# A change to a kernel

A Trainium2 kernel in raw Bass. Each change is traced through the code before it is run; then its result is given, and at the end why.

## The inputs

From the reference program:

~~~python
D_MODEL = 1024
BATCH = 1
SEQ = 512
DEPTH = 2
CHUNK = 64
MEM_LEN = 256
EPS = 1e-6
NEG_INF = -1e30
A_Q_HEADS = 8
A_KV_HEADS = 2
A_HEAD_DIM = 64
A_WINDOW = 128
A_WIN_CHUNKS = A_WINDOW // CHUNK
A_WIDTH = A_Q_HEADS * A_HEAD_DIM
B_HEADS = 4
B_KEY_DIM = 128
B_VAL_DIM = 128
B_WIDTH = B_HEADS * B_VAL_DIM
ROT_BASE = 10000.0
C_WIDTH = D_MODEL
C_CONV = 3
X_HEADS = 4
X_HEAD_DIM = D_MODEL // X_HEADS
EVEN_SPLITS = (A_WIDTH,
               A_KV_HEADS * A_HEAD_DIM,
               A_KV_HEADS * A_HEAD_DIM,
               A_WIDTH,
               B_HEADS * B_KEY_DIM,
               B_HEADS * B_KEY_DIM,
               B_WIDTH,
               B_WIDTH)
EVEN_IN = sum(EVEN_SPLITS)
EVEN_SPLIT_POINTS = tuple(int(p) for p in np.cumsum(EVEN_SPLITS)[:-1])
MIX_WIDTH = A_WIDTH + B_WIDTH
ODD_IN = 4 * C_WIDTH
N_EVEN = (DEPTH + 1) // 2
N_ODD = DEPTH // 2
DEPTH_2 = 1
POOL_WINDOWS = (2, 4, 8, 16)
POOL_GROUPS = 4
POOL_GROUP_DIM = D_MODEL // 8
MLA_HEADS = 8
def setup_inputs(seed=0):
    out = dict(first_inputs(seed))
    for name, value in second_inputs(seed + 1).items():
        if name != "x":
            out[name + "_2"] = value
    return out
def setup_inputs(seed=0):
    import zlib
    import numpy as np
    out = dict(_drawn_inputs(seed))
    spreads = {}
    factors = {'e_norm': 3.01,
     'e_sink': 64.0,
     'o_norm': 2.917,
     'o_conv_b': 3.846,
     'c_norm': 8.0,
     'c_mem_norm': 8.0,
     'gate_b_2': 6.28,
     'q_norm_g_2': 5.214,
     'kv_norm_g_2': 5.827,
     'mem_norm_g_2': 8.0,
     'b_router_group_2': 64.0,
     'b_router_expert_2': 31.384,
     'pool_scale_2': 8.0,
     'ffn_norm_g_2': 4.813}
    for name, (base, spread) in spreads.items():
        noise = np.random.default_rng([zlib.crc32(name.encode()), seed]).standard_normal(out[name].shape)
        drawn = base * np.exp(spread * noise) if base else spread * noise
        out[name] = __import__('jax').numpy.asarray(drawn.astype(out[name].dtype))
    for name, factor in factors.items():
        out[name] = (out[name] * factor).astype(out[name].dtype)
    return out
~~~

## The kernel

This version passes the check below. Parts that the changes do not touch are left out, as marked.

~~~python
from contextlib import ExitStack
import numpy as np
import concourse.bass as bass
from concourse import mybir
F32 = mybir.dt.float32
F32R = mybir.dt.float32r
I32 = mybir.dt.int32
U32 = mybir.dt.uint32
ALU = mybir.AluOpType
ACT = mybir.ActivationFunctionType
AX = mybir.AxisListType
P = 128
T = 512
TT = T // P
D = 1024
# ... lines 16 to 22 left out
BANKS = 4
# ... lines 24 to 40 left out
STREAM = [
# ... lines 42 to 48 left out
    ("o1", 8, 8, "each"),
    ("kvd", 2, 2, "each"), ("kr", 1, 1, "each"), ("qd", 3, 3, "each"),
    ("uv0", 1, 4, "each"), ("uk0", 1, 4, "each"), ("uq0", 3, 8, "turned"),
    ("uv1", 1, 4, "each"), ("uk1", 1, 4, "each"), ("uq1", 3, 9, "turned"),
    ("pool", 4, 4, "each"), ("br_mla", 16, 16, "each"),
    ("k2", 4, 4, "each"), ("v2", 4, 2, "last"), ("pool_w", 1, 4, "each"),
# ... lines 55 to 61 stand in the diff
    UNIT0[_name], ACC0[_name] = _u, _a
    for _i in range(_n):
        if _name in ("g_pool", "g_mem"):
            _done = _a + 4 * (_i // 3) + (1, 2, 4)[_i % 3]
        else:
            _done = _a + (_accs * (_i + 1) // _n if _ends == "each" else _accs)
        if _ends == "turned":
            RELEASE.append(("full", _a + (5, 6, 4)[_i]))
        elif _ends == "each" or _i == _n - 1:
            RELEASE.append(("full", _done))
# ... lines 72 to 77 left out
LAID_OUT = ["e_aq", "e_ak", "e_bq", "e_bk", "e_av", "e_bv", "e_ag", "e_bg", "e_out", "k0", "v0a", "v0b", "q0", "o0",
            "conv", "o_out", "k1", "v1a", "v1b", "q1", "o1", "qd", "kvd", "kr", "uv0", "uk0", "uq0", "uv1", "uk1", "uq1",
            "br_mla", "pool", "k2", "v2", "pool_w", "g_pool", "xq", "g_mem", "w_out"]
_units = {_name: _n for _name, _n, _, _ in STREAM}
_units["kr"] = 2
# ... lines 83 to 91 left out
def build(nc, stream, x_in, mem_in, mem2_in, vectors, tables, decay, window, causal, pool_edge, positions, ident_in,
          router_w, router_b, iota_in, slot_in, before_in, w_gu, w_dn, out):
    ctx = ExitStack()
    with ctx:
        def sb(name, shape, dt=F32):
            return ctx.enter_context(nc.sbuf_tensor(name, shape, dt))
        def sem(name):
            return ctx.enter_context(nc.semaphore(name))
# ... lines 100 to 104 left out
        U = sb("U", [P, KT, T])
# ... lines 106 to 109 left out
        sq = sb("sq", [P, 2, T])
# ... lines 111 to 116 left out
        rck = sb("rck", [P, 4])
# ... lines 118 to 145 left out
        G = ps("G", [P, BANKS, T])
        S = ps("S", [P, 2, T])
# ... lines 148 to 165 left out
        full = sem("acc_full")
        evac = sem("acc_evacuated")
# ... lines 168 to 188 left out
        dve_order = sem("dve_order")
# ... lines 190 to 201 left out
        decay_land = sem("decay_landed")
        mla_land = sem("mla_tables_landed")
        edge_land = sem("edge_landed")
        pos_land = sem("positions_landed")
        consts = sem("consts")
        fm_root = sem("first_root")
# ... lines 208 to 213 stand in the diff
        raw_up = sem("rows_copied")
        rt_in = sem("router_input")
        rt_full = sem("router_full")
        rt_d = sem("router_arg")
        rt_e = sem("router_exp")
        tm_hi = sem("by_token_high")
# ... lines 220 to 296 left out
        ret_root, ret_rinv = [A(3072, T), sq[:, 1, :]], A(3584, T)
# ... lines 298 to 304 left out
        RBq, RBk = A(0, T), A(512, T)
        krope = A(1024, 2, T)
        cos2, sin2 = A(2048, T), A(2560, T)
        cosq, sinq = A(3072, T), A(3584, T)
        rope_pos, rope_cos, rope_sin, rope_ang, rope_turns = A(9216, T), A(9216, T), A(9728, T), A(10240, T), A(10752, T)
        kr_part = A(9216, 2, T)
# ... lines 311 to 313 left out
        qrope = A(4992, 2, T)
        vh = A(6016, 4, T)
        mP, mPT = A(8064, 2, T), A(9088, 4, T)
        qn, kn = U[:, 0:4, :], U[:, 4:8, :]
# ... lines 318 to 342 left out
        before = A(10624, P)
# ... lines 344 to 393 left out
        def _(sp):
# ... lines 395 to 417 left out
            sp.wait_ge(full, ACC0["w_out"] + KT)
# ... lines 419 to 458 left out
        def _(pool):
            nc.gpsimd.memset(ones[:, :], 1.0).then_inc(consts, 1)
            nc.gpsimd.memset(eps[:, :], EPS).then_inc(consts, 1)
            def lows(first, last):
                with pool.Fori(first // RING, last // RING) as r:
                    for s in range(RING):
                        pool.wait_ge(high, r * RING + (s + 1))
                        nc.gpsimd.tensor_tensor(lo_ring[:, s, :], w_ring[:, s, :], hi_ring[:, s, :],
                                                ALU.subtract).then_inc(low, 1)
# ... lines 468 to 482 left out
        def _(act):
            act.wait_ge(consts, 2)
            state = {"high": 0}
            def highs_through(n):
                while state["high"] <= min(n, LOADED_PADDED - 1):
                    m = state["high"]
                    act.wait_ge(landed[m % RING], 16 * (m // RING + 1))
                    if m >= RING:
                        kind, value = RELEASE[m - RING]
                        act.wait_ge(full if kind == "full" else used, value)
                    nc.scalar.activation(hi_ring[:, m % RING, :], w_ring[:, m % RING, :], ACT.Copy).then_inc(high, 1)
# ... lines 494 to 496 left out
            def norm_tile(name, f, src, gain, dst, ready):
# ... lines 498 to 503 left out
                nc.scalar.activation(sq[:, (base + f) % 2, 0:w], src, ACT.Square).then_inc(xsq, 1)
                if split:
                    nc.scalar.activation(dst, src, ACT.Identity, scale=gain).then_inc(xhi, 1)
# ... lines 507 to 520 left out
                if sink:
                    i = nc.scalar.activation(esnk[:, at(u), 0:heads], snk[:, at(u), 0:heads], ACT.Exp)
                i.then_inc(s_exp, 1)
            def copy_t(u, dst, width, shape=None):
                act.wait_ge(t_full, u + 1)
                src = TR[:, 0:width]
# ... lines 527 to 532 stand in the diff
            def gate(acc, g, logits, result, func, bias=0.0):
                act.wait_ge(evac, acc + 1)
                nc.scalar.activation(result[:, g % 2, :], logits[:, g % 2, :], func, bias=bias).then_inc(gate_done, 1)
            nc.scalar.activation(first_use[:, :], eps[:, :], ACT.Square)
            highs_through(0)
            act.wait_ge(vec_land, 16)
# ... lines 539 to 542 left out
            for f in range(KT):
                if f >= 2:
                    act.wait_ge(ssq, f - 1)
                nc.scalar.activation(sq[:, f % 2, :], X[:, f, :], ACT.Square).then_inc(xsq, 1)
# ... lines 547 to 581 left out
            for h in range(4):
# ... lines 583 to 595 left out
                nc.scalar.activation(sq[:, 0, :], ret_o(h), ACT.Square).then_inc(rsq, 1)
# ... lines 597 to 609 left out
            def residual(stage, norm, gain, split=True):
                for f in range(KT):
                    unit_done(stage, f)
                    norm_tile(norm, f, X[:, f, :], V(gain, f) if gain else None, xa_hi[:, f, :],
                              (evac, ACC0[stage] + f + 1))
# ... lines 615 to 651 left out
            for i, (dst, arg) in enumerate(((cos2, rope_cos), (sin2, rope_sin))):
                act.wait_ge(rope_f, i + 1)
                nc.scalar.activation(dst, arg, ACT.Sin).then_inc(rope_s, 1)
            i, tile0 = NB["fm"][0], NB["fm"][1]
            for f in range(KT):
                unit_done("o1", f)
                act.wait_ge(evac, ACC0["o1"] + f + 1)
# ... lines 659 to 663 left out
                nc.scalar.activation(sq[:, 0, :], X[:, f, :], ACT.Square).then_inc(xsq, 1)
                act.wait_ge(ssq, tile0 + 2 * f)
                nc.scalar.activation(sq[:, 1, :], X[:, f, :], ACT.Square, scale=V("final1", f)).then_inc(xsq, 1)
            unit_done("kvd", 0)
            act.wait_ge(col_full, i + 1)
            nc.scalar.activation(root[:, :], O[:, 0:4], ACT.Sqrt, bias=eps[:, :], scale=1.0 / D).then_inc(fm_root, 1)
            act.wait_ge(fm_mid, 1)
            nc.scalar.activation(root[:, :], fm_ss[:, :], ACT.Sqrt, bias=eps[:, :], scale=1.0 / D).then_inc(col_root, 1)
            unit_done("kvd", 1)
            for j in range(2):
# ... lines 674 to 679 stand in the diff
                if j:
                    unit_done("qd", j)
                norm_tile("qd", j, U[:, j, :], V("q_norm", j), lat_hi[:, j, :], (evac, ACC0["qd"] + j + 1))
            base = SU["mla"]
            unit_done("uv0", 0)
# ... lines 685 to 690 stand in the diff
                for u in range(3):
                    one(16 * half + u)
                for u in range(16 * half, 16 * half + 16):
                    t = u % TT
                    copy_t(base + u, mPT[:, 0:t + 1, t * P:(t + 1) * P], P * (t + 1), True)
                    if u % 16 in (0, 2):
                        unit_done(f"uq{half}", 1 + u % 16 // 2)
# ... lines 698 to 726 left out
            for g in range(4):
                high_of((evac, ACC0["pool_w"] + g + 1), p_y32[:, g % 2, :], yb_hi[:, 4 + g, :])
            def merged_high(f):
                high_of((y_ready, YB["merged"] + f + 1), U[:, f, :], xa_hi[:, f, :])
            def branch(stage, g0, bias, last=False):
                for f in range(0, KT, 2):
# ... lines 733 to 735 left out
                    if last and f == KT - 2:
                        act.wait_ge(full, ACC0[stage] + 2 * f + 2)
# ... lines 738 to 767 left out
            def raw_rows(f):
                act.wait_ge(tr_full, f + 1)
                src = row_bank(f).rearrange("p (t n) -> p t n", t=TT)
                nc.scalar.activation(ex_raw[:, :, f * P:(f + 1) * P], src, ACT.Copy).then_inc(raw_up, 1)
            for f in range(KT):
                unit_done("w_out", f)
                norm_tile("ffn", f, X[:, f, :], None, None, (evac, ACC0["w_out"] + f + 1))
                if f == 5:
                    act.wait_ge(rk_land, 32)
                    for dst, src in ((before_r, before), (ones_r, ones[:, :])):
                        nc.scalar.activation(dst, src, ACT.Copy).then_inc(rk_tab, 1)
# ... lines 779 to 785 left out
            for t in range(TT):
                nc.scalar.activation(tok_hi[:, t, :], ex_raw[:, t, :], ACT.Copy, scale=rc[:, t:t + 1]).then_inc(tm_hi, 1)
            for t in range(TT):
                nc.scalar.activation(row32[t], ex_raw[:, t, :], ACT.Copy, scale=rc[:, t:t + 1]).then_inc(row_up, 1)
# ... lines 790 to 793 left out
            def gathered(it):
                for b in range(2):
                    act.wait_ge(ga_full, it * 4 + (b + 1))
                    nc.scalar.activation(xg[:, 2 * b:2 * b + 2, :], G[:, b, :].rearrange("p (a b) -> p a b", b=2 * P),
                                         ACT.Copy).then_inc(xg_a, 1)
            def quad(it, more=True):
# ... lines 800 to 802 left out
                def hidden_t(p):
                    act.wait_ge(ht_full, it * 2 + (p + 1))
                    nc.scalar.activation(hid_t[p], pair_bank[p][:, 0:2 * P], ACT.Copy).then_inc(ht_ready, 1)
                def result(c):
                    act.wait_ge(dn_full, it * 4 + (c + 1))
                    nc.scalar.activation(ys_hi[:, c, :], G[:, c, :], ACT.Copy,
# ... lines 809 to 826 left out
            def final(again, added):
                i, base = NB["f2"][0], NB["f2"][1] - 1 + again * SUMMED
                for f in range(KT):
# ... lines 830 to 834 left out
                    nc.scalar.activation(sq[:, f % 2, :], X[:, f, :], ACT.Square).then_inc(xsq, 1)
# ... lines 836 to 851 left out
        def _(dve):
# ... lines 853 to 855 left out
            def note(ins):
                ins.then_inc(dve_order, 1)
                state["n"] += 1
            def settle():
                dve.wait_ge(dve_order, state["n"])
            def do(ins):
                note(ins)
                settle()
            def norm_tile(name, f, src, gain, hi, lo):
                i, base, sbase, n, w, split = NB[name]
                if split:
                    dve.wait_ge(xhi, sbase + f + 1)
                    nc.vector.scalar_tensor_tensor(lo, src, gain, hi, ALU.mult, ALU.subtract).then_inc(xlo, 1)
                dve.wait_ge(xsq, base + f + 1)
                if f == 0:
                    if i:
                        dve.wait_ge(col_full, i)
                    nc.vector.tensor_copy(sumsq[:, 0:w], sq[:, (base + f) % 2, 0:w]).then_inc(ssq, 1)
                else:
                    dve.wait_ge(ssq, base + f)
                    nc.vector.tensor_tensor(sumsq[:, 0:w], sumsq[:, 0:w], sq[:, (base + f) % 2, 0:w],
                                            ALU.add).then_inc(ssq, 1)
            def norm_cols(name, dst):
                i, _, _, n, w, _ = NB[name]
                dve.wait_ge(col_root, i + 1)
                do(nc.vector.reciprocal(dst[:, 0:w // P], root[:, 0:w // P]))
                for t in range(w // P):
                    ins = nc.vector.tensor_scalar(sq[:, 0, t * P:(t + 1) * P], ident[:, :], dst[:, t:t + 1], None,
                                                  ALU.mult)
                    if t < w // P - 1:
                        note(ins)
                ins.then_inc(diag, 1)
            def norm_bc(name, dst):
                i, w = BC[name], NB[name][4]
                dve.wait_ge(bc_full, i + 1)
                nc.vector.tensor_copy(dst[:, 0:w], TR[:, 0:w]).then_inc(rb_ready, 1)
# ... lines 892 to 895 left out
            def take(a):
                dve.wait_ge(full, a + 1)
            def scaled(a, dst, by, w=T, done=1):
                take(a)
                nc.vector.tensor_tensor(dst, G[:, a % BANKS, 0:w], by, ALU.mult).then_inc(evac, done)
            def by_token(a, dst, col):
                take(a)
                nc.vector.tensor_scalar(dst, G[:, a % BANKS, 0:T], col, None, ALU.mult).then_inc(evac, 1)
            def rotate_pair(a, heads, cos, sin):
                take(a + 1)
                pA, pB = G[:, a % BANKS, :], G[:, (a + 1) % BANKS, :]
                for i, (bank, table) in enumerate(((pA, cos), (pB, sin), (pA, sin))):
                    note(nc.vector.tensor_tensor(rot4[:, i, :], bank, table, ALU.mult))
                nc.vector.tensor_tensor(rot4[:, 3, :], pB, cos, ALU.mult).then_inc(evac, 2)
                settle()
                dve.wait_ge(evac, a + 2)
                for e in range(2):
                    r = slice(64 * e, 64 * e + 64)
# ... lines 914 to 930 stand in the diff
                s = score(u, 0, heads * width).rearrange("p (h w) -> p h w", h=heads)
                if mask is None:
                    do(nc.vector.tensor_reduce(mx[:, at(u), 0:heads], s, AX.X, ALU.max))
                else:
                    low = NEG
                    if mask_at:
                        do(nc.vector.tensor_reduce(mx[:, at(u), 1:2], score(u, 0, mask_at), AX.X, ALU.max))
                        low = mx[:, at(u), 1:2]
                    part = score(u, mask_at, width)
                    do(nc.vector.tensor_tensor_reduce(part, part, mask, 1.0, low, ALU.add, ALU.max,
# ... lines 941 to 943 left out
            def negative_maxima(u, width, scale, mask, sink):
                dve.wait_ge(s_full, u + 1)
                for h in range(2):
                    part = score(u, h * width, (h + 1) * width)
                    note(nc.vector.tensor_tensor_reduce(part, part, mask, -scale, nsink[:, sink + h:sink + h + 1],
                                                        ALU.add, ALU.min, nb[:, at(u), h:h + 1]))
                settle()
                nc.vector.tensor_tensor(snk[:, at(u), 0:2], nb[:, at(u), 0:2], nsink[:, sink:sink + 2],
                                        ALU.subtract).then_inc(s_max, 1)
            def normalise(u, heads, width, probs, sink=False):
# ... lines 954 to 958 left out
                for h in range(heads):
                    part = prob(probs, u, h * width, (h + 1) * width)
                    ins = nc.vector.tensor_scalar(part, part, rcp[:, at(u), h:h + 1], None, ALU.mult)
                    if h < heads - 1:
                        note(ins)
                ins.then_inc(s_norm, 1)
            yl = {"high": 0, "low": 0}
            def low_of(src, hi, lo, signal):
                yl["high"] += 1
                dve.wait_ge(y_high, yl["high"])
                nc.vector.tensor_tensor(lo, src, hi, ALU.subtract).then_inc(signal, 1)
# ... lines 970 to 974 left out
            for f in range(KT):
                dve.wait_ge(xhi, f + 1)
                nc.vector.scalar_tensor_tensor(xa_lo[:, f, :], X[:, f, :], V("e_norm", f), xa_hi[:, f, :], ALU.mult,
                                               ALU.subtract).then_inc(xlo, 1)
            for f in range(KT):
                dve.wait_ge(xsq, f + 1)
                if f == 0:
                    nc.vector.tensor_copy(sumsq[:, :], sq[:, 0, :]).then_inc(ssq, 1)
                else:
                    dve.wait_ge(ssq, f)
                    nc.vector.tensor_tensor(sumsq[:, :], sumsq[:, :], sq[:, f % 2, :], ALU.add).then_inc(ssq, 1)
            dve.wait_ge(boot, 64)
            norm_end("e", rc, RB)
            note(nc.vector.tensor_tensor(cosT, cosT, RB[:, :], ALU.mult))
            do(nc.vector.tensor_tensor(sinT, sinT, RB[:, :], ALU.mult))
            for j in range(4):
                scaled(ACC0["e_aq"] + j, aq[:, j, :], RB[:, :])
# ... lines 992 to 994 left out
            note(nc.vector.tensor_tensor(ak[0:64, 0, :], G[0:64, a % BANKS, :], RB[0:64, :], ALU.mult))
            nc.vector.tensor_tensor(ak[64:P, 1, :], G[64:P, a % BANKS, :], RB[64:P, :], ALU.mult).then_inc(evac, 1)
            for name, dst in (("e_bq", bq), ("e_bk", bk)):
                for pair in range(2):
                    rotate_pair(ACC0[name] + 2 * pair, dst[:, 2 * pair:2 * pair + 2, :], cosT, sinT)
            a = ACC0["e_av"]
            scaled(a, e_gs[:, 0, :], RB[:, :])
            do(nc.vector.memset(arena[:, 0:1024], 0.0))
            dve.wait_ge(av_t, 1)
            for h in range(2):
                d = slice(64 * h, 64 * h + 64)
                nc.vector.tensor_copy(av[:, :, h, d], TR[:, :].rearrange("p (t d) -> p t d", d=P)[:, :, d]
                                      ).then_inc(av_up, 1)
            for t in range(TT):
                by_token(ACC0["e_bv"] + t, bv[:, t, :], rc[:, t:t + 1])
# ... lines 1010 to 1023 left out
            for u in range(16):
# ... lines 1025 to 1031 left out
                if t == 0:
                    scaled(ACC0["e_ag"] + j, e_gl[:, (GB["ag"] + j) % 2, :], RB[:, :])
# ... lines 1034 to 1048 left out
            def ret_inverse(h, half):
                r = slice(half * (T // 2), (half + 1) * (T // 2))
# ... lines 1051 to 1090 left out
            def residual(stage, norm, gain, beside=None, later=0):
                tiles = 0
                for f in range(KT):
# ... lines 1094 to 1097 left out
                    nc.vector.tensor_tensor(X[:, f, :], X[:, f, :], G[:, a % BANKS, :], ALU.add).then_inc(evac, 1)
# ... lines 1099 to 1107 left out
            def rotation_angles():
# ... lines 1109 to 1116 left out
                for dst, quarter in ((rope_cos, 0.25), (rope_sin, 0.0)):
# ... lines 1118 to 1120 left out
                    do(nc.vector.scalar_tensor_tensor(dst, turns, -c1, ang, ALU.mult, ALU.add))
                    do(nc.vector.scalar_tensor_tensor(dst, turns, -c2, dst, ALU.mult, ALU.add))
                    do(nc.vector.scalar_tensor_tensor(dst, turns, -c3, dst, ALU.mult, ALU.add))
                    do(nc.vector.tensor_scalar(dst, dst, quarter * two_pi, float(np.float32(np.pi)), ALU.add, ALU.min))
                    nc.vector.tensor_scalar(dst, dst, -float(np.float32(np.pi)), None, ALU.max).then_inc(rope_f, 1)
            def cross(i, norm):
                for j in range(KT):
                    scaled(ACC0[f"k{i}"] + j, xk[:, j, :], RBm[:, :], MEM)
# ... lines 1129 to 1132 left out
                for c in range(2):
                    for m in range(MT):
                        by_token(ACC0[f"v{i}" + "ab"[c]] + m, xv[:, m, c * T:(c + 1) * T], rcm[:, m:m + 1])
                if i:
                    rotation_angles()
                for j in range(KT):
                    scaled(ACC0[f"q{i}"] + j, U[:, j, :], RB[:, :])
# ... lines 1140 to 1156 left out
            for f in range(KT):
                a = ACC0["conv"] + 4 * f
                scaled(a, c_gb, RB[:, :])
                scaled(a + 1, c_gc, RB[:, :])
                scaled(a + 2, c_u, RB[:, :])
                dve.wait_ge(evac, a + 3)
# ... lines 1163 to 1168 left out
                scaled(a + 3, c_gl[:, g % 2, :], RB[:, :])
# ... lines 1170 to 1177 left out
            do(nc.vector.memset(krope, 0.0))
# ... lines 1179 to 1181 left out
            for f in range(KT):
                take(ACC0["o1"] + f)
                nc.vector.tensor_tensor(X[:, f, :], X[:, f, :], G[:, (ACC0["o1"] + f) % BANKS, :],
                                        ALU.add).then_inc(evac, 1)
                dve.wait_ge(xhi, split0 + f + 1)
                nc.vector.scalar_tensor_tensor(xa_lo[:, f, :], X[:, f, :], fm_gain[:, f:f + 1], xa_hi[:, f, :],
                                               ALU.mult, ALU.subtract).then_inc(xlo, 1)
                for e, total in enumerate((sumsq[:, :], sumsq_f)):
                    dve.wait_ge(xsq, tile0 + 2 * f + e + 1)
                    if f == 0:
                        if e == 0:
                            dve.wait_ge(col_full, i)
                        nc.vector.tensor_copy(total, sq[:, e, :]).then_inc(ssq, 1)
                    else:
                        dve.wait_ge(ssq, tile0 + 2 * f + e - 1)
                        nc.vector.tensor_tensor(total, total, sq[:, e, :], ALU.add).then_inc(ssq, 1)
# ... lines 1198 to 1204 left out
            for t in range(TT):
                note(nc.vector.tensor_scalar(sq[:, 0, t * P:(t + 1) * P], ident[:, :], rc[:, t:t + 1], None, ALU.mult))
            for t in range(TT):
                ins = nc.vector.tensor_scalar(diag_f[:, t * P:(t + 1) * P], ident[:, :], rcf[:, t:t + 1], None,
                                              ALU.mult)
                if t < TT - 1:
                    note(ins)
            ins.then_inc(diag, 1)
            dve.wait_ge(bc_full, i + 1)
            note(nc.vector.tensor_copy(RB[:, :], TR[:, :]))
            nc.vector.tensor_copy(RBf, O[:, :]).then_inc(rb_ready, 1)
            settle()
            dve.wait_ge(rb_ready, i + 1)
            for j in range(2):
                scaled(ACC0["kvd"] + j, U[:, 3 + j, :], RB[:, :])
                norm_tile("kvd", j, U[:, 3 + j, :], V("kv_norm", j), lat_hi[:, 3 + j, :], lat_lo[:, 3 + j, :])
            note(nc.vector.tensor_tensor(cosq, cos2, RB[:, :], ALU.mult))
# ... lines 1222 to 1240 stand in the diff
                if j == 1:
                    norm_cols("qd", rcq)
            norm_bc("qd", RBq)
            note(nc.vector.tensor_tensor(cosq, cos2, RBq, ALU.mult))
            do(nc.vector.tensor_tensor(sinq, sin2, RBq, ALU.mult))
            LATE = (3, 4, 6, 7, 8, 10, 11, 12)
            def beside(n):
                a = ACC0["uv1"] + n
                take(a)
                bank = G[:, beside_bank(n), :]
                if n < TT:
                    nc.vector.tensor_scalar(vh1[:, :, n * P:(n + 1) * P], bank.rearrange("p (h d) -> p h d", h=4),
                                            rck[:, n:n + 1], None, ALU.mult).then_inc(evac, 1)
                else:
                    nc.vector.tensor_tensor(kn1[:, n - TT, :], bank, RBk, ALU.mult).then_inc(evac, 1)
            for half in range(2):
                if half:
# ... lines 1258 to 1268 stand in the diff
                def mla_low(j):
                    low_of(O[:, :], yb_hi[:, j, :], yb_lo[:, j, :], o_free)
                for u in range(3):
                    top(16 * half + u)
                normalise(base + 16 * half, 1, P, mP)
                scaled(a + 5, qn[:, 3, :], RBq, done=3 + half)
                for u in range(16 * half, 16 * half + 16):
# ... lines 1276 to 1283 left out
                    if half and u % 16 in LATE:
                        f = LATE.index(u % 16)
                        note(nc.vector.scalar_tensor_tensor(X[:, f, :], X[:, f, :], V("final1", f), RBf,
                                                            ALU.mult, ALU.mult))
                mla_low(4 * half + 3)
            settle()
            dve.wait_ge(edge_land, 16)
            for g in range(4):
                a = ACC0["pool"] + g
                take(a)
                if g == 0:
                    for z in (pu, pa, pb_):
                        note(nc.vector.memset(z[:, 0:16], 0.0))
                    settle()
                scaled(a, pu[:, 16:16 + T], RB[:, :])
                dve.wait_ge(evac, a + 1)
                src = pu
                for lag in range(g + 1):
                    dst = pa if src is not pa else pb_
                    do(nc.vector.tensor_tensor(dst[:, 16:16 + T], src[:, 16:16 + T],
                                               src[:, 16 - 2 ** lag:16 + T - 2 ** lag], ALU.add))
                    src = dst
                y = pooled[g]
                do(nc.vector.scalar_tensor_tensor(y, src[:, 16:16 + T], 1.0 / 2 ** (g + 1), pu[:, 16:16 + T],
                                                  ALU.mult, ALU.subtract))
                do(nc.vector.tensor_tensor(y[:, 0:16], src[:, 16:32], edge[:, g, :], ALU.mult))
                nc.vector.tensor_tensor(y[:, 0:16], y[:, 0:16], pu[:, 16:32], ALU.subtract).then_inc(y_ready, 1)
                dve.wait_ge(y_ready, YB["pooled"] + g + 1)
            for f in range(KT):
                g = GB["mla"] + f
                a = ACC0["br_mla"] + 2 * f
                scaled(a, b_gl[:, g % 2, :], RB[:, :])
# ... lines 1316 to 1319 left out
                nc.vector.tensor_tensor(U[:, f, :], G[:, (a + 1) % BANKS, :], b_gs[:, g % 2, :],
                                        ALU.mult).then_inc(evac, 1)
# ... lines 1322 to 1328 left out
            for j in range(4):
                scaled(ACC0["k2"] + j, k2t[:, j, :], RBm[:, :], MEM)
            for m in range(MT):
                by_token(ACC0["v2"] + m, v2t[:, m, :], rcm[:, m:m + 1])
            for g in range(4):
                a = ACC0["pool_w"] + g
                take(a)
                nc.vector.tensor_scalar(p_y32[:, g % 2, :], G[:, a % BANKS, :], V("pool_scale", g), None,
                                        ALU.mult).then_inc(evac, 1)
                low_of(p_y32[:, g % 2, :], yb_hi[:, 4 + g, :], yb_lo[:, 4 + g, :], y_low)
            def branch(stage, g0, last=False):
                for f in range(0, KT, 2):
                    a = ACC0[stage] + 2 * f
                    for e in range(2):
                        scaled(a + e, b_gl[:, (g0 + f + e) % 2, :], RB[:, :])
# ... lines 1344 to 1346 left out
                    for e in range(2):
                        dve.wait_ge(gate_done, g0 + f + e + 1)
                        take(a + 2 + e)
                        nc.vector.tensor_tensor(b_tmp, G[:, (a + 2 + e) % BANKS, :], b_gs[:, (g0 + f + e) % 2, :],
                                                ALU.mult).then_inc(evac, 1)
                        dve.wait_ge(evac, a + 3 + e)
# ... lines 1353 to 1359 left out
            for j in range(4):
                scaled(ACC0["xq"] + j, q2[:, j, :], RB[:, :])
# ... lines 1362 to 1380 left out
            for f in range(KT):
                a = ACC0["w_out"] + f
                take(a)
                nc.vector.tensor_tensor(X[:, f, :], X[:, f, :], G[:, a % BANKS, :], ALU.add).then_inc(evac, 1)
                dve.wait_ge(evac, a + 1)
# ... lines 1386 to 1433 left out
            nc.vector.tensor_tensor(r_t[0][:, :, 0:GROUPS], lg, spread(r_s[0], GROUPS), ALU.subtract).then_inc(rt_d, 1)
            nc.vector.tensor_tensor(r_s[8].unsqueeze(2), r_top[:, :, 1:2], r_top[:, :, 0:1],
                                    ALU.subtract).then_inc(rt_d, 1)
            dve.wait_ge(m_ready, 1)
            def rows_low(t):
                dve.wait_ge(tm_hi, t + 1)
                nc.vector.scalar_tensor_tensor(tok_lo[:, t, :], ex_raw[:, t, :], rc[:, t:t + 1], tok_hi[:, t, :],
                                               ALU.mult, ALU.subtract).then_inc(tm_lo, 1)
# ... lines 1442 to 1481 left out
            nc.vector.tensor_tensor(slot_table[:, :, :, 2:5:2], by_pair, slot_table[:, :, :, 1:4:2],
                                    ALU.subtract).then_inc(tab_ready, 1)
            dve.wait_ge(flag, 1)
            def slot_weights(src, dst):
                for e in range(2):
                    ps_, lo = slice(e * SLOTS, (e + 1) * SLOTS), 1 + 2 * e
                    nc.vector.tensor_reduce(dst[ps_, :], src[ps_, :, lo:lo + 2], AX.X, ALU.add).then_inc(nx_ready, 1)
            def slot_tokens(it, src):
                dve.wait_ge(ix_full, it + 1)
                nc.vector.tensor_scalar(slot_token, src[:, :, 0], 1.0, 0.0, ALU.subtract, ALU.max).then_inc(ix_ready, 1)
# ... lines 1492 to 1508 left out
            def square_sum(again, f):
                base = NB["f2"][1] - 1 + again * SUMMED
                dve.wait_ge(xsq, NB["f2"][1] + again * KT + f + 1)
                if f == 0:
                    dve.wait_ge(col_full, NB["f2"][0] + again)
                    nc.vector.tensor_copy(sumsq[:, :], sq[:, 0, :]).then_inc(ssq, 1)
                else:
                    dve.wait_ge(ssq, base + f)
                    nc.vector.tensor_tensor(sumsq[:, :], sumsq[:, :], sq[:, f % 2, :], ALU.add).then_inc(ssq, 1)
            def quad(it, r, before=True, more=True, squares=False, primed=False):
# ... lines 1519 to 1522 left out
                def results(p):
                    for c in range(2 * p, 2 * p + 2):
                        dve.wait_ge(ys_h, it * 4 + (c + 1))
                        nc.vector.scalar_tensor_tensor(ys_lo[:, c, :], G[:, c, :], wslot[:, p:p + 1],
                                                       ys_hi[:, c, :], ALU.mult, ALU.subtract).then_inc(ys_l, 1)
# ... lines 1528 to 1597 left out
        def _(pe):
# ... lines 1599 to 1607 left out
            def bank_free(a):
                if a >= BANKS:
                    pe.wait_ge(evac, a - BANKS + 1)
            def unit_ready(n):
                pe.wait_ge(low, n + 1)
            def tile(name, i, hi, lo, w=T, acc=None, k0=0, k=KT, part=0, ready=None):
# ... lines 1614 to 1623 left out
                ins.then_inc(full, 1)
            def first_two(name, hi, lo, ready, cut, bank_ready=None, beside=None):
                for ks in (range(cut), range(cut, KT)):
                    for i in range(2):
# ... lines 1628 to 1639 left out
                        if ks[-1] == KT - 1:
                            ins.then_inc(full, 1)
            def piece(name, i, hi, lo, ks):
# ... lines 1643 to 1649 left out
                if ks[-1] == KT - 1:
                    ins.then_inc(full, 1)
            def wide(name, units, tiles, hi, lo, k0=0, k=KT, beside=None):
                a = ACC0[name]
                per = k // units
                for i in range(units):
                    n = UNIT0[name] + i
                    unit_ready(n)
                    for t in range(tiles):
# ... lines 1659 to 1665 left out
                        if i == units - 1:
                            ins.then_inc(full, 1)
# ... lines 1668 to 1677 left out
            def norm_bc(name):
                i, w = BC[name], NB[name][4]
                pe.wait_ge(diag, i + 1)
                mm(TR[:, 0:w], ones[:, :], sq[:, 0, 0:w], start=True, stop=True).then_inc(bc_full, 1)
# ... lines 1682 to 1712 left out
            def values_by_token():
                pe.wait_ge(evac, ACC0["e_av"] + 1)
# ... lines 1715 to 1742 left out
            for u in range(4):
                pe.wait_ge(evac, ACC0["e_bv"] + u + 1)
# ... lines 1745 to 1764 left out
            def ret_sum(h):
                pe.wait_ge(evac, ACC0["e_bg"] + (1 if h < 3 else 4))
# ... lines 1767 to 1769 left out
                mm(ret_sums(h), ones[:, :], sq[:, 0, :], start=True, stop=True).then_inc(rsum, 1)
# ... lines 1771 to 1803 left out
            def cross(i, norm_name):
# ... lines 1805 to 1816 left out
                def scores(u):
                    hp, t = divmod(u, TT)
                    if u in (0, 2, 3, 4):
                        pe.wait_ge(evac, ACC0[f"q{i}"] + {0: 4, 2: 5, 3: 6, 4: 8}[u])
# ... lines 1821 to 1868 left out
            mm(TR[:, :], ones[:, :], sq[:, 0, :], start=True, stop=True)
            mm(O[:, :], ones[:, :], diag_f, start=True, stop=True).then_inc(bc_full, 1)
            tile("kr", 0, xa_hi, xa_lo)
# ... lines 1872 to 1879 left out
            wide("uv0", 1, TT, lat_hi, lat_lo, 3, 2)
            for j in range(4):
                tile("uk0", 0, lat_hi, lat_lo, acc=ACC0["uk0"] + j, k0=3, k=2, part=j)
                if j == 1:
                    norm_cols("qd")
            def beside(half, p):
# ... lines 1886 to 1889 left out
                bank = G[:, beside_bank(t), :]
                if kk == 0:
                    pe.wait_ge(evac, ACC0["uv1"] + t - 1 if t else ACC0["uq0"] + 3)
                    if t == 1:
                        pe.wait_ge(evac, ACC0["uv1"])
                    unit_ready(UNIT0["uv1"] if t < TT else UNIT0["uk1"])
                if t < TT:
                    rows_of = slice(t * P, (t + 1) * P)
                    ins = three(bank, UNIT0["uv1"], slice(kk * T, (kk + 1) * T), lat_hi[:, 3 + kk, rows_of],
                                lat_lo[:, 3 + kk, rows_of], kk == 0, kk == 1, True)
                else:
                    b = 2 * (t - TT) + kk
                    ins = three(bank, UNIT0["uk1"], slice(b * P, (b + 1) * P), lat_hi[:, 3 + kk, :],
                                lat_lo[:, 3 + kk, :], kk == 0, kk == 1)
                if kk == 1:
                    ins.then_inc(full, 1)
            def queries(half, i):
                j, a = UQ_ORDER[i], ACC0[f"uq{half}"] + i
                if half and i == 1:
                    pe.wait_ge(evac, a - 1)
                bank_free(a)
                for kk in range(3):
                    b = 3 * j + kk
                    n, c = UNIT0[f"uq{half}"] + b // BLOCKS, b % BLOCKS
                    unit_ready(n)
                    ins = three(G[:, a % BANKS, :], n, slice(c * P, (c + 1) * P), lat_hi[:, kk, :],
                                lat_lo[:, kk, :], kk == 0, kk == 2)
                ins.then_inc(full, 1 if i < 5 else 3 + half)
            for half in range(2):
                for i in range(half, 5):
                    queries(half, i)
                    if half == 0 and i == 0:
# ... lines 1922 to 1928 stand in the diff
                    q, w = slice(t * P, (t + 1) * P), P * (t + 1)
                    queries_ready(u)
                    scores_free(base + u)
                    s = score(base + u, 0, w)
                    keys = kn1 if half else kn
                    mm(s, qn[:, hh, q], keys[:, hh, 0:w], start=True, stop=False)
                    mm(s, qrope[:, hh // 2, q], krope[:, hh % 2, 0:w], start=False, stop=True).then_inc(s_full, 1)
# ... lines 1936 to 1940 left out
                for u in range(16 * half, 16 * half + 16):
# ... lines 1942 to 1950 left out
                    if u % TT == TT - 1:
# ... lines 1952 to 1955 left out
                        for kt in range(TT):
                            v = vh1[:, h % 4, kt * P:(kt + 1) * P] if half else vh[:, kt, h * P:(h + 1) * P]
# ... lines 1958 to 1971 left out
            for g in range(4):
                tile("pool_w", 0, yb_hi, yb_lo, acc=ACC0["pool_w"] + g, k0=g, k=1, part=g,
                     ready=lambda kk: (y_low, YL["pooled"] + g + 1))
            def branch(stage, k0, ready, begun=0):
                for f in range(0, KT, 2):
# ... lines 1977 to 1980 left out
                    for e in range(2):
                        tile(stage, f // 2 * 3 + 2, yb_hi, yb_lo, acc=a + 2 + e, k0=k0, k=4, part=e, ready=ready)
# ... lines 1983 to 1987 left out
            def scores2(u):
                hp, t = divmod(u, TT)
                if u in (0, 2, 3):
                    pe.wait_ge(evac, ACC0["xq"] + (2, 2, 3, 4)[u])
# ... lines 1992 to 2228 left out
def lay_out_stream(i):
# ... lines 2230 to 2253 left out
    pool, qd, kvd, kr, xq, g0, g1, g2 = split(i["w_in_2"][0], (512, 384, 256, 64, 512, D, D, D))
    out += units(qd) + units(kvd)
    out += units(np.tile(kr, (1, 2))) + units(np.tile(np.roll(kr, 32, axis=1), (1, 2)))
    uq = i["w_uq_2"][0].reshape(384, 8, 192)
    for half in range(2):
# ... lines 2259 to 2359 left out
~~~

## The check

Each version is built for the chip and then run in the instruction-level simulator with its race detector on. The run must end, and the outputs must be finite and agree with the reference within bounds. A version can fail by a data race, a semaphore race, a deadlock, NaN or inf, wrong values, a read of memory that it has not written, or a refusal by the build. The simulator fills memory that was never written with NaN and refuses most reads of bytes that still belong to an earlier tile.

## Change 1, to the kernel above

~~~diff
--- before.py
+++ after.py
@@ -55,7 +55,7 @@
     ("g_pool", 12, 16, "each"), ("xq", 4, 4, "each"), ("g_mem", 12, 16, "each"),
     ("w_out", 8, 8, "each"),
 ]
-UQ_ORDER = (4, 0, 1, 6, 2, 3)
+UQ_ORDER = (4, 6, 0, 1, 2, 3)
 UNIT0, ACC0, RELEASE = {}, {}, []
 _u = _a = _used = 0
 for _name, _n, _accs, _ends in STREAM:
@@ -208,6 +208,7 @@
         fm_mid = sem("second_sum_scaled")
         rope_f = sem("rope_arg")
         rope_s = sem("rope_sine")
+        swapped = sem("rope_halves_swapped")
         rt_land = sem("router_landed")
         rc_known = sem("ffn_norm_known")
         tr_full = sem("rows_transposed")
@@ -527,6 +528,12 @@
                 if shape:
                     src = src.rearrange("p (a b) -> p a b", b=P)
                 nc.scalar.activation(dst, src, ACT.Copy).then_inc(pt_ready, 1)
+            def swap_halves(a, dst):
+                act.wait_ge(full, a + 1)
+                for q in range(4):
+                    r, other = slice(32 * q, 32 * q + 32), slice(32 * (q ^ 1), 32 * (q ^ 1) + 32)
+                    ins = nc.scalar.activation(dst[other, :], G[r, a % BANKS, :], ACT.Copy)
+                ins.then_inc(swapped, 1)
             def high_of(ready, src, dst):
                 act.wait_ge(*ready)
                 nc.scalar.activation(dst, src, ACT.Copy).then_inc(y_high, 1)
@@ -674,6 +681,7 @@
                 norm_tile("kvd", j, U[:, 3 + j, :], V("kv_norm", j), lat_hi[:, 3 + j, :],
                           (evac, ACC0["kvd"] + j + 1))
             unit_done("kr", 0)
+            swap_halves(ACC0["kr"], kr_part[:, 1, :])
             unit_done("qd", 0)
             norm_root("kvd", 256)
             for j in range(3):
@@ -685,6 +693,8 @@
             norm_root("qd", 384)
             unit_done("uk0", 0)
             for half in range(2):
+                for e in range(2):
+                    swap_halves(ACC0[f"uq{half}"] + e, qrope[:, e, :])
                 unit_done(f"uq{half}", 0)
                 def one(u):
                     exps(base + u, 1, P * (u % TT + 1), 192 ** -0.5, mP)
@@ -914,17 +924,13 @@
                     note(nc.vector.tensor_tensor(heads[0:64, e, :], rot4[r, 0, :], rot4[r, 1, :], ALU.subtract))
                     note(nc.vector.tensor_tensor(heads[64:P, e, :], rot4[r, 2, :], rot4[r, 3, :], ALU.add))
                 settle()
-            def rotated(a, cos, sin, part=sq):
+            turned = {"n": 0}
+            def rotated(a, cos, sin, part, other):
                 take(a)
-                bank = G[:, a % BANKS, :]
-                note(nc.vector.tensor_tensor(part[:, 0, :], bank, cos, ALU.mult))
-                for q in range(4):
-                    r, other = slice(32 * q, 32 * q + 32), slice(32 * (q ^ 1), 32 * (q ^ 1) + 32)
-                    ins = nc.vector.tensor_tensor(part[other, 1, :], bank[r, :], sin[r, :], ALU.mult)
-                    if q < 3:
-                        note(ins)
-                ins.then_inc(evac, 1)
-                settle()
+                turned["n"] += 1
+                dve.wait_ge(swapped, turned["n"])
+                nc.vector.tensor_tensor(part, G[:, a % BANKS, :], cos, ALU.mult).then_inc(evac, 1)
+                do(nc.vector.tensor_tensor(other, other, sin, ALU.mult))
                 dve.wait_ge(evac, a + 1)
             def maxima(u, heads, width, scale, mask=None, mask_at=0):
                 dve.wait_ge(s_full, u + 1)
@@ -1222,19 +1228,22 @@
             do(nc.vector.tensor_tensor(sinq, sin2, RB[:, :], ALU.mult))
             norm_cols("kvd", rck)
             a = ACC0["kr"]
-            rotated(a, cosq, sinq, kr_part)
+            rotated(a, cosq, sinq, kr_part[:, 0, :], kr_part[:, 1, :])
             for e in range(2):
                 r = slice(64 * e, 64 * e + 64)
-                note(nc.vector.tensor_tensor(krope[r, e, :], kr_part[r, 0, :], kr_part[r, 1, :], ALU.subtract))
+                note(nc.vector.tensor_tensor(krope[r, e, :], kr_part[r, 0, :], kr_part[r, 1, :], ALU.add))
             settle()
             scaled(ACC0["qd"], U[:, 0, :], RB[:, :])
             norm_bc("kvd", RBk)
             for j in range(3):
                 if j:
                     scaled(ACC0["qd"] + j, U[:, j, :], RB[:, :])
+                if j == 2:
+                    for t in range(2):
+                        by_token(ACC0["uv0"] + t, vh[:, t, :], rck[:, t:t + 1])
                 norm_tile("qd", j, U[:, j, :], V("q_norm", j), lat_hi[:, j, :], lat_lo[:, j, :])
             base = SU["mla"]
-            for t in range(TT):
+            for t in range(2, TT):
                 by_token(ACC0["uv0"] + t, vh[:, t, :], rck[:, t:t + 1])
             for j in range(4):
                 scaled(ACC0["uk0"] + j, kn[:, j, :], RBk)
@@ -1258,11 +1267,10 @@
                     dve.wait_ge(o_full, 24 + 4)
                 a = ACC0[f"uq{half}"]
                 for e in range(2):
-                    rotated(a + 3 * e, cosq, sinq)
-                    do(nc.vector.tensor_tensor(qrope[:, e, :], sq[:, 0, :], sq[:, 1, :], ALU.subtract))
-                    scaled(a + 3 * e + 1, qn[:, 2 * e, :], RBq)
-                    if e == 0:
-                        scaled(a + 2, qn[:, 1, :], RBq)
+                    rotated(a + e, cosq, sinq, sq[:, e, :], qrope[:, e, :])
+                    do(nc.vector.tensor_tensor(qrope[:, e, :], sq[:, e, :], qrope[:, e, :], ALU.add))
+                for h in range(3):
+                    scaled(a + 2 + h, qn[:, h, :], RBq)
                 def top(u):
                     t = u % TT
                     maxima(base + u, 1, P * (t + 1), 192 ** -0.5, maskc, P * t)
@@ -1922,7 +1930,7 @@
                         norm_bc("qd")
                 def queries_ready(u):
                     if u % 16 in (0, 2, 3, 8, 12):
-                        pe.wait_ge(evac, ACC0[f"uq{half}"] + {0: 2, 2: 4, 3: 5, 8: 5, 12: 6}[u % 16])
+                        pe.wait_ge(evac, ACC0[f"uq{half}"] + {0: 3, 2: 4, 3: 5, 8: 5, 12: 6}[u % 16])
                 def scores(u):
                     h, t = divmod(u, TT)
                     hh = h % 4
~~~

### Trace

1. Diff inventory.
- `UQ_ORDER` becomes (4, 6, 0, 1, 2, 3), so both rope tiles come first.
- New semaphore `swapped`.
- New ACT helper `swap_halves`: four 32-partition copies from `G[:, a % BANKS]` to SBUF.
- ACT calls it for `kr` into `kr_part[:, 1, :]`, and for `uq{half}` tiles 0 and 1 into `qrope[:, e, :]`.
- DVE `rotated` is rewritten to two full-width multiplies.
- `krope` uses ADD. Two `uv0` evacuations move into the `qd` loop at j == 2.
- The `uq` block writes `sq[:, e, :]` and `qrope`, then heads 0 to 2 from a+2 to a+4.
- `queries_ready` for u = 0 goes from 2 to 3.

2. Algebra. Is the sign still right? The old result in block `other` is x[other]·cos − x[r]·sin[r]. With half blocks 1 and 2, a rotation needs opposite signs in the two outputs, so the old code is right only if sin[0:32] = −sin[32:64]. The new result is x[other]·cos + x[r]·sin[other], and sin[other] = −sin[r]. The two agree. The factors `RB` and `RBq` vary by token only. Both `krope` and `qrope` switched to `ALU.add`.

3. Head mapping. i = 0 is j = 4 (pair 0), i = 1 is j = 6 (pair 1), and i = 2..5 are heads 0..3. DVE does `rotated(a + e, ...)`, `scaled(a + 2 + h, qn[:, h, :])` for h = 0..2, and `scaled(a + 5, qn[:, 3, :])`. All match.

4. `queries_ready`. u = 0 waits for 3: both ropes are settled and head 0 is written. Head 1 starts at u = 4, after u = 2 waited for 4. Head 2 starts at u = 8 with 5, and head 3 at u = 12 with 6. DVE issues all five evacuations before `top(0)`, so u = 3 waiting for 5 blocks nothing new.

5. Weight release. Tile j uses blocks 3j..3j+2; `uv1` slices up to column 1024, so a unit holds 8 blocks. Unit 0 is last used by j = 2 (i = 4, full 5), unit 1 by j = 3 (i = 5, full 6), and unit 2 by j = 6 (now i = 1, full 2). The table (5, 6, 4) is exact or late, never early.

6. PSUM access. Can ACT and DVE meet on one bank? ACT waits `full >= a + 1`. DVE executes `dve.wait_ge(swapped, turned["n"])` before it reads the bank, with n = 1 for kr, 2 and 3 for uq0, 4 and 5 for uq1. ACT issues them in that order. The bank goes back to PE through DVE's `evac`, which follows `swapped`. Only the last of the four copies increments; the Trainium skill's PSUM page calls ScalarE's queue strict FIFO, and the increment belongs to an engine instruction, so it fires on completion. The copies read PSUM and write 4-byte SBUF data at quadrant starts, one tensor input each. The DVE multiplies start at partition 0 on both inputs.

7. `kr_part[:, 1, :]` is A(9728, T), the bytes of `rope_sin`. Its earlier reader is the `Sin` activation on ACT itself; DVE waits for that activation's `rope_s`, and ACT waits for DVE's later `evac` counts of o1 and kvd before the copy. `diag_f` is read by PE before `tile("kr", ...)`, so it is finished when `full` counts kr. DVE reads the copied bytes only after `swapped`.

8. kr progress. DVE `norm_cols("kvd")` needs ACT's `norm_root("kvd")`, which now stands behind the swap. The swap needs only PE's kr tile, which does not need `rck`. The chain is open-ended, with no cycle.

9. Moved `uv0`. At j = 2 DVE has evacuated qd+2. With kvd at k, uv0 starts at k+6; tile 0 needs evac k+3 and tile 1 needs k+4, both reached. `rck` was set by `norm_cols("kvd", rck)`. ACT needs evac qd+3 for its third norm tile, given before the moved takes. PE needs `lat_*[3:5]`, not `lat_*[2]`, for uv0. The lines between kr and `wide("uv0")` are left out, but `evac` still counts in accumulator order.

10. `qrope` in half 1. Can ACT overwrite it while PE reads half 0's queries? DVE used to write only after `dve.wait_ge(o_full, 24 + 4)`; `swap_halves` itself has no such wait, and `full >= ACC0["uq1"] + 1` may be met early since `queries(1, 0)` runs outside `range(half, 5)`. But ACT reaches the swap only after `copy_t(base + 15, ...)`, whose `t_full` wait needs the transpose of unit 15. That transpose needs the probabilities made from `scores(15)`, the last half-0 reader of `qrope`. PE matmuls complete in program order. Half-1 scores wait for DVE's evacuations. The overwrite is ordered.

11. `sq`. `sq[:, 0]` held the qd diagonal; `norm_bc("qd")` on DVE waits for `bc_full`, after PE's read. `sq[:, 1]` held a qd square already summed by DVE. The product is read after `dve.wait_ge(evac, a + 1)`, which its own increment completes.

12. Deadlock through weights, half 0. The swap of uq0+1 now needs unit uq0+2 while ACT has only done `unit_done("uk0", 0)`. Does the ring reach that far? In the old code, preparing unit uq0+RING waited for full `_a + 5`, which needs i = 3, hence unit uq0+2 ready before it. So RING is at least 3, and, if `unit_done` prepares through its unit plus RING, uk0+RING covers uq0+2. Bank freeing for i = 0 and 1 needs only uk0 evacuations, made before `rotated`.

13. Deadlock, half 1. `queries(1, 1)` now needs unit uq1+2 = uq0+7. The printed calls in half 0 end with `unit_done("uq0", 2)`, reaching uq0+2+RING. RING of 5, or a `unit_done` for uk1 in the left-out ACT lines, is needed before the swap. Those lines and RING's value are not shown. uv1 and uk1 are consumed by `beside` during half 0, so their release conditions can be met there. The printed lines show no cycle, but do not close this fully. The other PE wait, `evac >= a - 1`, is met by DVE's half-0 `beside` work.

14. Weighing. Values, bank sharing and the `qrope` overwrite all close. The riskiest new access is ACT's half-1 write of `qrope`, closed by the `t_full` wait in `copy_t`. The remaining exposure is a hang at the half-1 swap if unit uq1+2 is not prepared by then, which hangs on lines not shown. The forecast is a pass, with a deadlock as the main alternative.

Verdict before the run: it passes the check (chance of passing: 77 in 100).

### Result

The version passed the check. It also gave the right result on a Trainium2 chip.

## Why change 1 passed

A near version failed with a data race:

~~~text
PsumBankConflict: PSUM bank conflict (core 0): DVE READ(G) and the earlier Activation READ(G) both use PSUM bank 0, partitions 0-31, and nothing orders them: the earlier instruction is Activation instruction #471 and engine DVE is only synchronized with Activation instructions through #469.
Prior Instruction I-1890 : ACT Activation wait:S[acc_full]>=145 out=[dt.float32@arena_set+365440:[[11264, 32], [1, 512]]] in=[dt.float32@G_set:[[2048, 32], [1, 512]], 0, 1, 0] func=ActivationFunctionType.Copy 
[cut]
~~~

From that version to this one:

~~~diff
--- before.py
+++ after.py
@@ -56,5 +56,5 @@
     ("w_out", 8, 8, "each"),
 ]
-UQ_ORDER = (4, 0, 1, 6, 2, 3)
+UQ_ORDER = (4, 6, 0, 1, 2, 3)
 UNIT0, ACC0, RELEASE = {}, {}, []
 _u = _a = _used = 0
@@ -695,5 +695,5 @@
             for half in range(2):
                 for e in range(2):
-                    swap_halves(ACC0[f"uq{half}"] + 3 * e, qrope[:, e, :])
+                    swap_halves(ACC0[f"uq{half}"] + e, qrope[:, e, :])
                 unit_done(f"uq{half}", 0)
                 def one(u):
@@ -928,9 +928,8 @@
             def rotated(a, cos, sin, part, other):
                 take(a)
-                note(nc.vector.tensor_tensor(part, G[:, a % BANKS, :], cos, ALU.mult))
                 turned["n"] += 1
                 dve.wait_ge(swapped, turned["n"])
-                nc.vector.tensor_tensor(other, other, sin, ALU.mult).then_inc(evac, 1)
-                settle()
+                nc.vector.tensor_tensor(part, G[:, a % BANKS, :], cos, ALU.mult).then_inc(evac, 1)
+                do(nc.vector.tensor_tensor(other, other, sin, ALU.mult))
                 dve.wait_ge(evac, a + 1)
             def maxima(u, heads, width, scale, mask=None, mask_at=0):
@@ -1269,9 +1268,8 @@
                 a = ACC0[f"uq{half}"]
                 for e in range(2):
-                    rotated(a + 3 * e, cosq, sinq, sq[:, e, :], qrope[:, e, :])
+                    rotated(a + e, cosq, sinq, sq[:, e, :], qrope[:, e, :])
                     do(nc.vector.tensor_tensor(qrope[:, e, :], sq[:, e, :], qrope[:, e, :], ALU.add))
-                    scaled(a + 3 * e + 1, qn[:, 2 * e, :], RBq)
-                    if e == 0:
-                        scaled(a + 2, qn[:, 1, :], RBq)
+                for h in range(3):
+                    scaled(a + 2 + h, qn[:, h, :], RBq)
                 def top(u):
                     t = u % TT
@@ -1933,5 +1931,5 @@
                 def queries_ready(u):
                     if u % 16 in (0, 2, 3, 8, 12):
-                        pe.wait_ge(evac, ACC0[f"uq{half}"] + {0: 2, 2: 4, 3: 5, 8: 5, 12: 6}[u % 16])
+                        pe.wait_ge(evac, ACC0[f"uq{half}"] + {0: 3, 2: 4, 3: 5, 8: 5, 12: 6}[u % 16])
                 def scores(u):
                     h, t = divmod(u, TT)
~~~

The change could most easily have broken in `rotated`. ACT's `swap_halves` and DVE both read `G[:, a % BANKS, :]` on the same quadrants. The Trainium skill's PSUM page says two different engines on one bank and quadrant collide, read against read included.

The passing code puts `dve.wait_ge(swapped, turned["n"])` before the DVE multiply that reads the bank. The fourth copy increments `swapped`, and the counts match: 1 for `kr`, 2 and 3 for uq0, 4 and 5 for uq1.

The near version issued `note(nc.vector.tensor_tensor(part, G[:, a % BANKS, :], cos, ALU.mult))` ahead of that wait. Its message fits. `acc_full>=145` means a = 144, bank 0. The output offset 365440 is 32·11264 + 4992, that is partition 32 of `qrope[:, 0, :]`, so the ACT instruction is the q = 0 copy of a first uq tile. Which half is not settled by the print. The DVE partner is cut off; likely it is the cosine multiply.

In the passing version `evac` rides on that multiply, which comes after `swapped`. PE therefore gets the bank only when both readers are done. The new tile order is not what removes this conflict.

The trace in hindsight. The forecast was right. Step 6 decided it: it quotes the `swapped` wait before the bank read and counts n correctly. Recounted: `uq1`+2 is `uq0`+7, and 2 + 5 = 7 gives RING 5 in step 13; step 5's true releases are 5, 6 and 2 against (5, 6, 4); step 9's tiles need k+3 and k+4 with k+6 reached. Step 13 rested on left-out lines and named a possible hang; the simulator pass and the chip result show it does not occur. Step 12 guessed how far `unit_done` prepares, and step 7 treated `diag_f`, whose place is not printed. The trace never asked who last used the bytes of `qrope` before half 0; the race detector reported nothing there.

To carry over. When part of a PSUM evacuation moves to a second engine, check that one engine's completion is waited for before the other's first read of that bank and quadrant, even when both only read, and that the bank is released after both.
